# A change to a kernel

A Trainium2 kernel in raw Bass. Each change is traced through the code before it is run; then its result is given, and at the end why.

## The inputs

From the reference program:

~~~python
D_MODEL = 1024
BATCH = 1
SEQ = 512
DEPTH = 1
RWKV_HEADS = 8
RWKV_HEAD = 64
RWKV_W = RWKV_HEADS * RWKV_HEAD
DIFF_HEADS = 4
DIFF_QK = 64
DIFF_V = 2 * DIFF_QK
DIFF_W = DIFF_HEADS * DIFF_V
MIX_W = RWKV_W + DIFF_W
DECAY_LORA = 64
ICLR_LORA = 64
GATE_LORA = 160
RWKV_COLS = [RWKV_W, RWKV_W, RWKV_W, DECAY_LORA, ICLR_LORA, GATE_LORA]
SHIFT_COLS = sum(RWKV_COLS)
DIFF_COLS = [DIFF_HEADS * 2 * DIFF_QK, DIFF_HEADS * 2 * DIFF_QK, DIFF_W]
PROJ_W = SHIFT_COLS + sum(DIFF_COLS)
D_FF = 2816
FFN_RES = 0.5
Q_BLOCK = 128
NORM_EPS = 1e-6
GN_EPS = 64e-5
SUBLN_EPS = 1e-5
_first_inputs = first_inputs
_narrow_inputs = first_inputs
GRID_W = 64
CTX_LEN = 256
D_CONV = 1024
CONV_WIDTH = 31
N_HEADS = 8
QK_NOPE = 128
QK_ROPE = 64
V_DIM = 128
Q_LORA = 384
KV_LORA = 256
ROPE_THETA = 10000.0
ATTN_SCALE = (QK_NOPE + QK_ROPE) ** -0.5
D_FF_2 = ((8 * D_MODEL // 3 + 255) // 256) * 256
EPS = 1e-6
_OFF_Q = 2 * D_CONV
_OFF_KV = _OFF_Q + Q_LORA
_OFF_KR = _OFF_KV + KV_LORA
def setup_inputs(seed=0):
    out = dict(first_inputs(seed))
    for name, value in second_inputs(seed + 1).items():
        if name != "x":
            out[name + "_2"] = value
    for name, value in third_inputs(seed + 2).items():
        if name != "x":
            out[name + "_3"] = value
    return out
def setup_inputs(seed=0):
    import zlib
    import numpy as np
    out = dict(_drawn_inputs(seed))
    spreads = {}
    factors = {'g_q_2': 3.362,
     'g_kv_2': 3.874,
     'ln1_g_3': 2.697,
     'p_3': 5.81,
     'ln1_b_3': 6.504,
     'ple_gate_w_3': 8.0,
     'ple_proj_w_3': 5.798}
    for name, (base, spread) in spreads.items():
        noise = np.random.default_rng([zlib.crc32(name.encode()), seed]).standard_normal(out[name].shape)
        drawn = base * np.exp(spread * noise) if base else spread * noise
        out[name] = __import__('jax').numpy.asarray(drawn.astype(out[name].dtype))
    for name, factor in factors.items():
        out[name] = (out[name] * factor).astype(out[name].dtype)
    return out
~~~

## The kernel

This version passes the check below. Parts that the changes do not touch are left out, as marked.

~~~python
import itertools
from contextlib import ExitStack, contextmanager
import concourse.bass as bass
from concourse import mybir
F32 = mybir.dt.float32
F32R = mybir.dt.float32r
ALU = mybir.AluOpType
ACT = mybir.ActivationFunctionType
AX = mybir.AxisListType
P = 128
SEQ = 512
TT = SEQ // P
CTX = 256
KEYS = CTX + SEQ
D = 1024
DT = D // P
# ... lines 17 to 32 left out
VEC_COLS = [
    ("ffn1_pre_g", 8), ("ffn1_post_g", 8), ("mix_pre_g", 8), ("mix_post_g", 8),
    ("shift_mu", 15), ("w0", 4), ("a0", 4), ("k_k", 4), ("k_a", 4), ("r_k", 4),
    ("gn_w", 4), ("gn_b", 4), ("subln", 1), ("ffn2_pre_g", 8), ("ffn2_post_g", 8), ("lam", 4),
# ... lines 37 to 41 left out
VEC = {}
NVEC = 0
for _name, _n in VEC_COLS:
# ... lines 45 to 51 stand in the diff
class Kit:
    pass
class Pieces:
    def __init__(self, first, rest):
        self.first, self.rest = first, rest
# ... lines 57 to 67 left out
    first = SEM_SETS[_uses[0] % 2]
# ... lines 69 to 77 left out
def macro(nc, first=None, counted=True):
    first = first or MACRO_SETS[_uses[1] % 2]
# ... lines 80 to 83 left out
        def sem(name):
            s = ctx.enter_context(nc.semaphore(f"{name}_{used[0]}", first + used[0]))
            used[0] += 1
            assert first + used[0] <= (MACRO_SETS + SEM_SETS)[1 + (first >= 150)]
            return s
        m.sem = sem
# ... lines 90 to 97 left out
def col(k, name, i=0):
    c = VEC[name] + i
    return k.vecs[:, c:c + 1]
def mat(k, name):
    return k.mats[:, MAT[name], :]
# ... lines 103 to 106 left out
def keep_busy(k, pe, bank, n, cols=slice(0, SEQ)):
    moving = k.mats[:, 0:4, :].rearrange("p m n -> p (m n)")
    for _ in range(n):
        pe.matmul(k.ps[:, bank, cols], mat(k, "ones"), moving[:, cols], start=True, stop=True)
# ... lines 111 to 122 left out
def next_hi(k, act, c):
    act.wait_ge(k.chunk_done, c + 1)
    make_hi(k, act, c + SPLIT)
def next_lo(k, dve, c):
    make_lo(k, dve, c + SPLIT)
# ... lines 128 to 132 left out
def linear(k, n, unroll, entries, evac_act, evac_dve, banks=4, sems=(), pool=None, credits=()):
    g0 = k.chunk
    k.chunk += n
    with stage(k.nc, "acc_free", *sems) as (block, acc_free, *more):
        S = Kit()
        S.acc_free = acc_free
        S.more = more
# ... lines 140 to 181 left out
def dense(k, n_out, kt, h, evac_act, evac_dve, sems=(), banks=4, pool=None, credits=()):
# ... lines 183 to 197 left out
    linear(k, n_out * per, unroll, entries, wrap(evac_act), wrap(evac_dve), banks, sems, pool,
# ... lines 199 to 201 left out
class Background:
    def __init__(self, k, ctx, n, h, banks, evac_act, evac_dve, first=104):
        self.k, self.n, self.h, self.banks = k, n, h, banks
        self.evac_act, self.evac_dve = evac_act, evac_dve
        self.g0, self.at = k.chunk, 0
        k.chunk += n
        self.left, self.passed = (ctx.enter_context(k.nc.semaphore(name, first + i))
                                  for i, name in enumerate(("background_left", "background_passed")))
    def gaps(self, *counts):
        out = []
        for c in counts:
            end = min(8 * self.n, self.at + c)
# ... lines 214 to 224 left out
    def pe(self, pe, gap):
        for s in gap:
            i, t = s // 8, s % 8
            if t == 0:
                pe.wait_ge(self.k.split_ready, self.g0 + i + 1)
                if i >= len(self.banks):
                    pe.wait_ge(self.left, i - len(self.banks) + 1)
# ... lines 232 to 239 left out
    def dve(self, dve, gap):
        for i in self.ended(gap):
            next_lo(self.k, dve, self.g0 + i)
            self.evac_dve(dve, i, self)
# ... lines 244 to 252 left out
    def dve(self, dve, gap):
        pass
# ... lines 255 to 258 left out
def norm(k, src, nt, n, width, eps, gain, dst, shift=None, center=False, scale_x=None):
# ... lines 260 to 262 left out
    with ExitStack() as ctx:
        sq = ctx.enter_context(k.nc.sbuf_tensor(k.name("sq"), [P, 2, n], F32))
# ... lines 265 to 270 left out
        def _(pe):
# ... lines 272 to 275 left out
            for t in range(nt):
                pe.wait_ge(sq_ready, t + 1)
# ... lines 278 to 280 left out
        def _(act):
# ... lines 282 to 284 left out
            for t in range(nt):
                if t >= 2:
                    act.wait_ge(sq_used, t - 1)
                if center:
                    act.wait_ge(centred, t + 1)
                act.activation(sq[:, t % 2, :], src[:, t, :], ACT.Square).then_inc(sq_ready, 1)
            act.wait_ge(sq_used, nt)
            act.activation(rstd[:, 1, :], total, ACT.Ln, bias=k.eps[eps], scale=1.0 / width)               .then_inc(log_ready, 1)
            act.wait_ge(log_ready, 1)
            act.activation(rstd[:, 0, :], rstd[:, 1, :], ACT.Exp, scale=-0.5).then_inc(rstd_ready, 1)
# ... lines 295 to 299 left out
        def _(dve):
            if center:
                dve.wait_ge(mean_ready, 2)
                for t in range(nt):
                    dve.tensor_tensor(src[:, t, :], src[:, t, :], rstd[:, 0, :],
                                      ALU.subtract).then_inc(centred, 1)
            dve.wait_ge(rstd_ready, 1)
# ... lines 307 to 383 left out
        self.k, self.x, self.gain, self.h, self.sq, self.tmp, self.rs = k, x, gain, h, sq, tmp, rs
        self.bank = bank
        self.hi, self.lo, self.sq_ready = m.sem("feed_hi"), m.sem("feed_lo"), m.sem("feed_sq_ready")
# ... lines 387 to 397 left out
        act.activation(self.rs, self.tmp, ACT.Exp, scale=-0.5).then_inc(self.rs_ready, 1)
# ... lines 399 to 430 left out
        self.bank = bank
        self.hi, self.lo, self.sq_ready = m.sem("half_hi"), m.sem("half_lo"), m.sem("half_sq_ready")
# ... lines 433 to 447 left out
        act.activation(self.rs, self.tmp, ACT.Exp, scale=-0.5).then_inc(self.rs_ready, 1)
# ... lines 449 to 474 left out
    def pe_lead(self, pe, g0, outs, between=None):
# ... lines 476 to 501 left out
    def __init__(self, k, m, x, sq, tmp, rs, bank, eps=1e-6):
        self.k, self.x, self.sq, self.tmp, self.rs, self.bank, self.eps = k, x, sq, tmp, rs, bank, eps
        self.sq_ready, self.sq_used = m.sem("factor_sq_ready"), m.sem("factor_sq_used")
# ... lines 505 to 514 left out
        act.activation(self.rs, self.tmp, ACT.Exp, scale=-0.5).then_inc(self.rs_ready, 1)
# ... lines 516 to 540 left out
        self.g0 = k.chunk
        k.chunk += 2 * FFT
        self.gated, self.silu, self.upped = m.sem("gated"), m.sem("silu_ready"), m.sem("upped")
# ... lines 544 to 577 left out
    def dve(self, dve):
        k, rs = self.k, self.feed.rs
        self.feed.dve_ready(dve, self.g0)
        dve.wait_ge(self.feed.rs_ready, 1)
        for i in range(2 * FFT):
            h = i // 2
            if i >= self.feed.chunks:
                next_lo(k, dve, self.g0 + i)
            if i % 2 == 0:
                dve.tensor_tensor(self.sg[:, h % 2, :], k.ps[:, i % 4, :], rs, ALU.mult).then_inc(self.gated, 1)
                if h:
                    self.dve_low(dve, h - 1)
            else:
                dve.tensor_tensor(self.up[:, h % 2, :], k.ps[:, i % 4, :], rs, ALU.mult).then_inc(self.upped, 1)
                dve.wait_ge(self.silu, h + 1)
                dve.wait_ge(self.upped, h + 1)
                dve.tensor_tensor(self.up[:, h % 2, :], self.sg[:, h % 2, :], self.up[:, h % 2, :], ALU.mult)\
                   .then_inc(self.prod, 1)
        self.dve_low(dve, FFT - 1)
# ... lines 597 to 619 left out
    def dve(self, dve, i):
        k, j = self.k, i - 1
        if j < 0 or j >= len(self.tiles):
            return
        f = self.tiles[j]
        if j == 0:
            dve.wait_ge(self.c_ready, 1)
        dve.wait_ge(self.landed[j % 2], 16 * (j // 2 + 1))
        junk = k.ps[:, 6:8, :].rearrange("p a n -> p (a n)")
        if j:
            dve.wait_ge(self.used, self.sums(j))
        if f < 16:
            dve.scalar_tensor_tensor(junk, self.ring[:, j % 2, :], 1.0, self.rows[:, D:2 * D], ALU.mult, ALU.mult,
                                     accum_out=k.mod_c[:, f:f + 1]).then_inc(self.used, 1)
            dve.wait_ge(self.used, self.sums(j) + 1)
        dve.scalar_tensor_tensor(junk, self.ring[:, j % 2, :], 1.0, self.rows[:, 0:D], ALU.mult, ALU.mult,
                                 accum_out=k.mod_x[:, f:f + 1]).then_inc(self.used, 1)
class Normed:
    def __init__(self, k, m, kt, src, gain, x, y, sq, acc, tmp, a, bank, lead=None, src_ready=None,
                 free=(), mod=None):
        self.k, self.kt, self.src, self.gain, self.x, self.y = k, kt, src, gain, x, y
        self.sq, self.acc, self.tmp, self.a, self.bank = sq, acc, tmp, a, bank
        self.lead, self.src_ready, self.free, self.mod = lead, src_ready, free, mod
        self.per = (kt + 7) // 8
        self.g0 = k.chunk
# ... lines 645 to 680 left out
    def act(self, act):
        k = self.k
        last = DT * self.per - 1
# ... lines 684 to 705 left out
        act.activation(self.a, self.tmp, ACT.Exp, scale=-0.5).then_inc(self.a_ready, 1)
# ... lines 707 to 715 left out
    def dve(self, dve):
        for i in range(DT * self.per):
            next_lo(self.k, dve, self.g0 + i)
            if self.mod:
                self.mod.dve(dve, i)
            if i % self.per == 0 and i:
                self.dve_sum(dve, i // self.per - 1)
# ... lines 723 to 862 left out
    def dve(self, dve):
        for i in range(self.cut):
            next_lo(self.k, dve, self.g0 + i)
            self.mod.dve(dve, i)
            if i % self.per == 0 and i:
                self.dve_sum(dve, i // self.per - 1)
        self.dve_sum(dve, self.split - 1)
        for i in range(self.cut, self.n):
            self.mod.dve(dve, i)
# ... lines 872 to 901 left out
        self.g0 = k.chunk
        k.chunk += SHIFTED
        self.left, self.late_ready, self.mixed = m.sem("left_bank"), m.sem("late_ready"), m.sem("mixed")
# ... lines 905 to 936 left out
    def dve(self, dve):
        k, rs = self.k, self.feed.rs
        self.feed.dve_ready(dve, self.g0)
        dve.wait_ge(self.feed.rs_ready, 1)
        for i in range(SHIFTED):
            if i >= self.feed.chunks:
                next_lo(k, dve, self.g0 + i)
            if i >= 2:
                dve.wait_ge(self.mixed, i - 1)
            dve.tensor_tensor(self.pj[:, i % 2, :], k.ps[:, i % 4, :], rs, ALU.mult).then_inc(self.left, 1)
            if i:
                self.dve_mix(dve, i - 1)
        self.dve_mix(dve, SHIFTED - 1)
# ... lines 950 to 998 left out
class DiffAttention:
    JOBS = [(h, i) for h in range(4) for i in range(TT)]
    STEPS = 2 * len(JOBS) + 2
# ... lines 1002 to 1010 left out
    def gaps(self, *counts):
        out = []
        for c in counts:
            end = min(self.STEPS, self.at + c)
# ... lines 1015 to 1052 left out
    def dve(self, dve, gap):
        k, s, st = self.k, self.s, self.st
        for step in gap:
            n = step // 2
            if n >= len(self.JOBS):
                continue
            w = (self.JOBS[n][1] + 1) * P
            if step % 2 == 0:
                e = slice(2 * (n % 2), 2 * (n % 2) + 2)
                dve.wait_ge(self.scores_ready, n + 1)
                dve.tensor_tensor(k.ps[:, 4:6, w - P:w], k.ps[:, 4:6, w - P:w], bcast_mid(mat(k, "after"), 2), ALU.add)\
                   .then_inc(self.masked, 1)
                dve.wait_ge(self.masked, n + 1)
                dve.tensor_reduce(st[:, e, 0:1], k.ps[:, 4:6, 0:w], AX.X, ALU.max).then_inc(self.max_ready, 1)
                dve.wait_ge(self.max_ready, n + 1)
                dve.tensor_scalar(st[:, e, 1:2], st[:, e, 0:1], -0.125, None, ALU.mult).then_inc(self.neg_ready, 1)
            else:
                e = 2 * (n % 2)
                dve.wait_ge(self.exp_ready, 2 * n + 2)
                dve.reciprocal(st[:, e:e + 2, 3:4], st[:, e:e + 2, 2:3]).then_inc(self.rec_ready, 1)
                dve.wait_ge(self.rec_ready, n + 1)
                dve.tensor_tensor(st[:, e + 1, 4:5], st[:, e + 1, 3:4], self.neg_lam, ALU.mult)\
                   .then_inc(self.coef_ready, 1)
                dve.tensor_scalar(s[:, e, 0:w], s[:, e, 0:w], st[:, e, 3:4], None, ALU.mult)\
                   .then_inc(self.p1_ready, 1)
                dve.wait_ge(self.coef_ready, n + 1)
                dve.wait_ge(self.p1_ready, n + 1)
                dve.scalar_tensor_tensor(s[:, e, 0:w], s[:, e + 1, 0:w], st[:, e + 1, 4:5], s[:, e, 0:w],
                                         ALU.mult, ALU.add).then_inc(self.p_ready, 1)
# ... lines 1082 to 1105 left out
def rwkv_prepare(k, rw, v_tok, sig, iclr, kk, sq, th, lora, pc, w65, i65, p65, q65, one65, lora_d, bg):
# ... lines 1107 to 1109 left out
    gaps = bg.gaps(12, 24, 24, 9, 9, 9, 9)
# ... lines 1111 to 1113 left out
    with ExitStack() as ctx:
# ... lines 1115 to 1155 left out
        def _(act):
# ... lines 1157 to 1161 left out
            for n in range(8):
                act.wait_ge(up_done, n + 1)
                act.activation((sig if n < 4 else iclr)[:, n % 4, :], k.ps[:, up_bank(n), :], ACT.Sigmoid,
                               bias=col(k, "w0" if n < 4 else "a0", n % 4)).then_inc(sig_ready, 1)
            for c in range(4):
                act.wait_ge(kk_ready, c + 1)
                act.activation(sq[:, c, :], kk[:, c, :], ACT.Square).then_inc(sq_ready, 1)
            bg.act(act, gaps[1])
            for c in range(4):
                act.wait_ge(clamped, c + 1)
                act.activation(sq[:, c, :], sq[:, c, :], ACT.Ln, scale=float(2 ** 30)).then_inc(log_ready, 1)
            for c in range(4):
                act.wait_ge(log_ready, c + 1)
# ... lines 1175 to 1186 left out
        def _(dve):
            for c in range(4):
                dve.tensor_scalar(kk[:, c, :], key[:, c, :], col(k, "k_k", c), None, ALU.mult).then_inc(kk_ready, 1)
# ... lines 1190 to 1237 left out
class Inverses:
# ... lines 1239 to 1253 left out
    def gp(self, gp, c, l):
        k, split = self.k, self.split
        eye = k.mats[:, MAT["eye"], 0:64]
# ... lines 1257 to 1304 left out
    def dve(self, dve, c, l):
        split = self.split
        for g in range(2):
            x, xt = self.x[g], self.xt(c, g)
            if l == 0:
                dve.wait_ge(self.t_done, self.twelve(c, 0, g))
                dve.tensor_tensor(split(x), split(self.tx[g]), bcast_mid(self.k.mats[:, MAT["eye"], 0:64], self.PAIRS),
                                  ALU.add).then_inc(self.x_added, 1)
                continue
            dve.wait_ge(self.x_done, self.ten(c, l, g))
            if l < self.LEVELS - 1:
                dve.wait_ge(self.x_added, self.added(c, l - 1, g))
                dve.tensor_tensor(x, x, self.tx[g], ALU.add).then_inc(self.x_added, 1)
            if l > 1:
                dve.wait_ge(self.xt_added, self.ten(c, l - 1, g))
            dve.tensor_tensor(xt, xt, self.out[g], ALU.add).then_inc(self.xt_added, 1)
def rwkv_matrices_and_inverses(k, rw, a_t, b_t, v_tok, tri, arb, rv, y, xt, tmp, diff):
# ... lines 1322 to 1324 left out
    last = len(jobs)
    halves = k.mats[:, MAT["halves"], :]
    names = ("mats_ready", "am_ready", "at_ready", "arb_ready", "v_ready", "kept")
    more = ("masked", "t_done", "t_copied", "x_done", "x_added", "xt_added", "xt_begun")
    with stage(k.nc, *names, *more) as (block, mats_ready, am_ready, at_ready, arb_ready, v_ready, kept, *sems):
# ... lines 1330 to 1332 left out
        gaps = diff.gaps(*[1] * 8, *middle * 3, 2, 1, 1, 1, 1, 2)
# ... lines 1334 to 1380 left out
        def _(dve):
            for n, (c, q, T) in enumerate(jobs):
# ... lines 1383 to 1395 left out
                dve.tensor_tensor(arb[:, 2 * c + q, T, :], ps[:, 2 * P + 64:3 * P], halves[:, 64:P],
# ... lines 1397 to 1399 left out
            diff.dve(dve, gaps[last])
            for l in range(1, inv.LEVELS):
                diff.dve(dve, gaps[last + l])
                inv.dve(dve, 3, l)
        @block.scalar
        def _(act):
            for n, (c, q, T) in enumerate(jobs):
                hp, hc = slice(64 * q, 64 * q + 64), slice(c * P + 64 * q, c * P + 64 * q + 64)
# ... lines 1408 to 1413 left out
            for l in range(inv.LEVELS):
                if l:
                    inv.act(act, 3, l)
                diff.act(act, gaps[last + l])
def rwkv_scan_and_finish(k, rw, a_t, pc, v_tok, b_tok, k_tok, xt, arb, rv, y, yd, lam, g_up, g_up_d,
                         s2, r0, u, tmp, sq_d, lg, sq, yg):
    nc = k.nc
    r, gate, bonus, out = rw[:, 3:7, :], rw[:, 7:11, :], rw[:, 11:15, :], rw[:, 3:7, :]
# ... lines 1422 to 1431 stand in the diff
        def rows(j):
            return slice(64 * (j % 2), 64 * (j % 2) + 64)
        def cols(f):
            return slice(256 * f, 256 * f + 256)
        def head(h):
            return h // 2, slice(64 * (h % 2), 64 * (h % 2) + 64), slice(h * 64, h * 64 + 64)
        def beside(pe, j):
            if j:
                pe.wait_ge(bank_left, j)
# ... lines 1441 to 1443 left out
            else:
                c = slice((j - 4) * P, (j - 3) * P)
# ... lines 1446 to 1460 left out
        def _(pe):
            for j in range(8):
# ... lines 1463 to 1505 left out
                mm.then_inc(y_done, 1)
                beside(pe, j)
                if j == 0:
# ... lines 1509 to 1522 stand in the diff
                act.wait_ge(bank_left, c + 1)
                act.activation(sq_d[:, c, :], sq_d[:, c, :], ACT.Ln, bias=k.eps[1e-5], scale=1.0 / P)\
                   .then_inc(diff_log, 1)
# ... lines 1526 to 1528 left out
            for j in range(8):
# ... lines 1530 to 1539 left out
                act.activation(sq_d[:, j, :] if j < 4 else gate[:, j - 4, :], k.ps[:, 7, :], ACT.Copy)\
                   .then_inc(bank_left, 1)
                if j == 1:
                    act.preload_act_table_set("natural_log_exp_and_others")
                if 3 <= j < 7:
                    diff_ln(j - 3)
                if j > 3:
# ... lines 1547 to 1556 stand in the diff
        @block.vector
        def _(dve):
            def add(dst, bank, sem):
                dve.tensor_tensor(dst, dst, k.ps[:, bank, 0:256].rearrange("p (a n) -> p a n", n=64),
# ... lines 1561 to 1568 left out
            def scale_diff(c):
                dve.wait_ge(diff_rs, c + 1)
                dve.scalar_tensor_tensor(yd[:, c, :], yd[:, c, :], lam[:, 6:7], sq_d[:, c, :],
                                         ALU.mult, ALU.mult).then_inc(biased, 1)
            def gated_bias(c):
                dve.wait_ge(bank_left, 5 + c)
                dve.scalar_tensor_tensor(bonus[:, c, :], bonus[:, c, :], col(k, "gn_b", c), gate[:, c, :],
                                         ALU.add, ALU.mult).then_inc(biased, 1)
            dve.memset(s2[:, :, :, :], 0.0).then_inc(zeroed, 1)
            for j in range(8):
                tp, T = rows(j), j // 2
                if j:
                    for f in range(2):
                        dve.wait_ge(as_ready, 2 * j - 1 + f)
                        dve.tensor_tensor(r0[tp, cols(f)], k.ps[tp, AS[f], cols(f)], rv[tp, T, cols(f)], ALU.add)\
                           .then_inc(r0_ready, 1)
# ... lines 1585 to 1590 stand in the diff
                dve.wait_ge(zeroed, 1)
                for q in range(2):
                    hp, o = slice(64 * q, 64 * q + 64), slice(64 * q, 64 * q + 64)
# ... lines 1594 to 1597 left out
                for q in range(2):
                    hp, o = slice(64 * q, 64 * q + 64), slice(64 * q, 64 * q + 64)
                    dve.wait_ge(sum_ready, 2 * j + q + 1)
                    if j:
                        dve.wait_ge(y_done, j)
                    dve.tensor_tensor(s2[hp, (j + 1) % 2, :, o], tmp[hp, :, :],
# ... lines 1604 to 1629 stand in the diff
    q, kk_d, v_d = qkv[:, 0:4, :], qkv[:, 4:8, :], qkv[:, 8:12, :]
    four = lambda name, kb: at(k, name, kb, [P, 4, SEQ])
    v_tok, sig, b_t, a_t, sq = (four(n, kb) for n, kb in (
# ... lines 1633 to 1651 left out
    rwkv_scan_and_finish(k, rw, a_t, pc, v_tok, b_tok, k_tok, xt, arb, rv, y, yd, lam, g_up, g_up_d,
                         at(k, "state", 70, [P, 2, 4, P]), at(k, "r0", 74, [P, 512]), at(k, "u", 76, [P, 512]),
                         at(k, "sum", 78, [P, 4, 64]), four("sq_d", 102), four("lg_y", 54), four("sq_y", 62),
                         four("yg", 86))
# ... lines 1656 to 1660 left out
    sg, up, sq = (at(k, n, kb + o, [P, 2, SEQ]) for n, o in (("sg", 0), ("up", 4), ("sq", 8)))
# ... lines 1662 to 1666 left out
    sg, up, sq, acc, a, rs = block_rings(k, 126)
    first, rest_hi, rest_lo = parts(k, "mid", 62, 8), at(k, "mid_rest_hi", 0, [P, FFT - 8, SEQ], F32R), \
# ... lines 1669 to 1759 left out
    sg, up, sq, acc, a, rs = block_rings(k)
# ... lines 1761 to 1822 left out
def first_block(k, x, vecs, mats, x_t, lora_d, g_up_d):
    nc = k.nc
    with nc.sbuf_tensor("arena_place", [P, 144 * 256], F32):
        rw, qkv, hm = at(k, "rw", 0, [P, 15, SEQ]), at(k, "qkv", 38, [P, 12, SEQ]), parts(k, "hm", 62, DT)
        rs = first_feed_forward(k, x, vecs, mats, x_t, rw, hm)
        def dve_evac(dve, i, bg):
            dve.wait_ge(k.chunk_done, bg.g0 + i + 1)
            dve.tensor_tensor(qkv[:, i, :], bg.bank(i), rs, ALU.mult).then_inc(bg.left, 1)
# ... lines 1831 to 1860 left out
    for i, (m, scale, g) in enumerate(((modx, 8, "g_mix"), (modc, 8, "g_mix"), (modx, 32, "g_ffn"))):
        dve.scalar_tensor_tensor(gains[:, i * DT:(i + 1) * DT], m[:, scale:scale + DT], 1.0,
                                 k.vecs[:, VEC[g]:VEC[g] + DT], ALU.add, ALU.mult).then_inc(made, 1)
class Shift:
# ... lines 1865 to 1870 left out
    def act_hi(self, act, t):
        act.wait_ge(self.val_ready, t + 1)
        act.activation(self.h[0][:, t, :], self.val(t), ACT.Identity, bias=self.shift(t)).then_inc(self.hi, 1)
# ... lines 1874 to 1891 left out
        g0 = k.chunk
# ... lines 1893 to 1995 left out
def latent_heads(k, hx, hc, qa, kv, kr, kr_odd, q_parts, kv_parts, qn, qr, kn, vt, table, sq, rs_q, rs_kv, turned,
# ... lines 1997 to 1999 left out
    bank = lambda o: k.ps[:, ring[o % 6], :]
# ... lines 2001 to 2003 left out
    with macro(k.nc) as m:
# ... lines 2005 to 2010 left out
        g0 = k.chunk
# ... lines 2012 to 2021 left out
        def finished(mm, o):
# ... lines 2023 to 2042 left out
        def _(pe):
            def swap(n):
# ... lines 2045 to 2367 left out
def second_block(k, x, rs, modx, modc, gains, ctx_d, rope_d):
# ... lines 2369 to 2372 left out
    scratch, gates = at(k, "scratch", 22, [P, 2 * KEYS + 6 * SEQ]), at(k, "gates", 40, [P, 16, SEQ])
    with nc.sbuf_tensor("attention_place", [P, 144 * 256], F32):
        sq, val, sg = (at(k, n, kb, [P, 2, SEQ]) for n, kb in (("sq", 140), ("val", 132), ("sg", 128)))
# ... lines 2376 to 2403 left out
    sq, rs_c, tmp = at(k, "conv_sq", 22, [P, 4, SEQ]), at(k, "conv_factor", 30, [P, SEQ]), at(k, "conv_log", 32, [P, SEQ])
# ... lines 2405 to 2413 left out
        g0 = k.chunk
# ... lines 2415 to 2570 left out
    sg, up, sq, acc, a, _ = block_rings(k)
# ... lines 2572 to 2586 left out
        g0 = k.chunk
# ... lines 2588 to 2755 left out
def norm_tiles(k, tiles, gain, scale, eps, ones="ones", bg=Idle(), slices=0, place=None):
    n_tiles = len(tiles)
    assert n_tiles % 4 == 0
    with ExitStack() as ctx:
        sb = lambda n: ctx.enter_context(k.nc.sbuf_tensor(k.name(n), [P, 4, SEQ], F32))
        sq, lg, rs = place or (sb("sq"), sb("lg"), sb("rs"))
        block, sq_ready, sum_ready, log_ready, rs_ready, done = ctx.enter_context(
            stage(k.nc, "sq_ready", "sum_ready", "log_ready", "rs_ready", "done"))
        gaps = bg.gaps(*[slices] * (n_tiles // 4))
# ... lines 2765 to 2808 left out
def branches_front(k, h, qkv, pool_in, mix, k_tok, v_tok, beta, nbeta, g, egc, ekg, egl, mix_d, mix_saved):
# ... lines 2810 to 2812 left out
    pre, sq = at(k, "pre", 117, [P, 4, SEQ + 3]), at(k, "norm_sq", 125.25, [P, 2, SEQ])
# ... lines 2814 to 2821 left out
    pool_chunk, g0 = b0 + 1 + POOL_AT, b0 + 26
# ... lines 2823 to 2827 left out
    both = (slice(0, 64), slice(64, P))
    by_pair = lambda ap: ap.rearrange("p c a -> p (c a)")
    steps = list(itertools.accumulate(w.bit_length() - 1 for w in POOLS))
    with macro(k.nc, 107) as m:
        ba_kept, pre_ready, tap_done, silu_done = (m.sem(n) for n in ("ba_kept", "pre_ready", "tap_done", "silu_done"))
        sq_ready, sum_ready, log_ready, rs_ready, normed = (
            m.sem(n) for n in ("sq_ready", "sum_ready", "log_ready", "rs_ready", "normed"))
# ... lines 2835 to 3029 left out
                dve.tensor_tensor(d[:, i, 0:16], src[:, pad:pad + 16], k.mats[:, MAT["count"], 16 * i:16 * i + 16],
                                  ALU.mult).then_inc(plus, 1)
# ... lines 3032 to 3103 left out
    both = (slice(0, 64), slice(64, P))
# ... lines 3105 to 3119 left out
        gaps = [bg.gaps(1, 1)[:] for n in range(2)] + [bg.gaps(1, 1, 2, 1, 2) for n in range(2, units)]
# ... lines 3121 to 3273 left out
class Centred:
    def __init__(self, k, m, x, sq, mean, rs, eps):
        self.k, self.x, self.sq, self.mean, self.rs, self.eps = k, x, sq, mean, rs, eps
        self.mean_done, self.mean_ready, self.centred = m.sem("mean_done"), m.sem("mean_ready"), m.sem("centred")
        self.sq_ready, self.sq_used = m.sem("ln_sq_ready"), m.sem("ln_sq_used")
        self.logged, self.rs_ready = m.sem("ln_log"), m.sem("ln_rs")
    def pe_mean(self, pe, t, bank):
        mm = pe.matmul(self.k.ps[:, bank, :], mat(self.k, "ones"), self.x[:, t, :], start=t == 0, stop=t == DT - 1)
        if t == DT - 1:
            mm.then_inc(self.mean_done, 1)
    def pe_square(self, pe, r, t, bank):
        pe.wait_ge(self.sq_ready, DT * r + t + 1)
        pe.matmul(self.k.ps[:, bank, :], mat(self.k, "ones"), self.sq[:, t % 2, :], start=t == 0, stop=t == DT - 1)\
          .then_inc(self.sq_used, 1)
    def act_mean(self, act, r, bank):
        act.wait_ge(self.mean_done, r + 1)
        act.activation(self.mean, self.k.ps[:, bank, :], ACT.Copy, scale=1.0 / D).then_inc(self.mean_ready, 1)
    def act_square(self, act, r, t):
        n = DT * r + t
        act.wait_ge(self.centred, n + 1)
        if n >= 2:
            act.wait_ge(self.sq_used, n - 1)
        act.activation(self.sq[:, t % 2, :], self.x[:, t, :], ACT.Square).then_inc(self.sq_ready, 1)
# ... lines 3297 to 3301 left out
        act.activation(self.rs, self.rs, ACT.Exp, scale=-0.5).then_inc(self.rs_ready, 1)
    def dve_centre(self, dve, t):
        dve.tensor_tensor(self.x[:, t, :], self.x[:, t, :], self.mean, ALU.subtract).then_inc(self.centred, 1)
def delta_scan_and_close(k, q, key, k_tok, v_tok, xt, attn, beta, egc, egl, o, gate, h, mix_d, p_d, out, bg, slices):
# ... lines 3306 to 3310 left out
    mixes = at(k, "mix_a", 80, [P, 6, SEQ]), at(k, "mix_b", 96, [P, 2, SEQ])
    mix = [mixes[t // 6][:, t % 6, :] for t in range(DT)]
    half = FF3T // 2
    mid = parts(k, "mid3", 80, half)
    relu, sq = at(k, "relu", 64, [P, 4, SEQ]), at(k, "ln_sq", 72, [P, 2, SEQ])
# ... lines 3316 to 3319 left out
    both = (slice(0, 64), slice(64, P))
# ... lines 3321 to 3324 left out
    o_at = lambda j: o[:, :, 64 * j:64 * j + 64]
    heads = lambda ap: ap.rearrange("p (h n) -> p h n", n=64)
    gaps = bg.gaps(*slices * 8)
    g0 = k.chunk
# ... lines 3329 to 3341 left out
    with macro(k.nc, 150) as m, ExitStack() as ctx:
        (seen_added, seen_sum, shift_ready, front_shifted, back_shifted, all_added, tail_sq, sq_added, tail_mean,
         tail_power, mean_ready, square_ready, var_ready, factor, tail_centred, pe_centred) = (
            ctx.enter_context(k.nc.semaphore("tail_" + n, 107 + i)) for i, n in enumerate(tail))
# ... lines 3346 to 3350 left out
        mix_in, gated, merged, o_hi, o_lo = (m.sem(n) for n in ("mix_in", "gated", "merged", "o_hi", "o_lo"))
# ... lines 3352 to 3366 left out
        def _(sp):
            for j in range(8):
                if j == 6:
                    sp.wait_ge(s_done, 6)
                    sp.dma_start(mixes[0][:, :, :], mix_d[:, 0:6, :]).then_inc(mix_in, 16)
                    sp.wait_ge(r0_ready, 2)
                    sp.dma_start(mixes[1][:, :, :], mix_d[:, 6:8, :]).then_inc(mix_in, 16)
# ... lines 3374 to 3384 left out
            sp.wait_ge(mix_in, 32)
            sp.wait_ge(stored, 16 * DT)
        @m.block.tensor
        def _(pe):
# ... lines 3389 to 3438 left out
                            mm.then_inc(k.chunk_done, 1)
            def chunk(c, hp, bank):
                for t in range(DT):
# ... lines 3442 to 3448 stand in the diff
                if i >= 4:
                    pe.wait_ge(x_out, i - 3)
                chunk(g0 + i, (oh, ol), i % 4)
# ... lines 3452 to 3553 left out
        def _(act):
            def gates(gap):
                bg.act(act, gap)
                if bg.ended(gap):
                    act.preload_act_table_set("natural_log_exp_and_others")
            def head_factor(j):
# ... lines 3560 to 3562 left out
                act.activation(ors[:, :], o_sum, ACT.Ln, bias=k.eps[1e-6], scale=1.0 / P).then_inc(olog, 1)
                act.wait_ge(olog, j + 1)
                act.activation(ors[:, :], ors[:, :], ACT.Exp, scale=-0.5).then_inc(ors_ready, 1)
            act.preload_act_table_set("natural_log_exp_and_others")
            for j in range(8):
                gates(gaps[3 * j])
                if j:
                    head_factor(j - 1)
                gates(gaps[3 * j + 1])
                act.wait_ge(o_done, j + 1)
# ... lines 3573 to 3583 stand in the diff
                    act.wait_ge(p_in, 16)
                    act.activation(ph[:, :, :], p[:, :, :], ACT.Copy).then_inc(p_hi, 1)
            def keep_p(f):
# ... lines 3587 to 3591 left out
            for t in range(DT):
                ln.act_square(act, 0, t)
                if t == 3:
                    next_hi(k, act, gp0)
            ln.act_factor(act, 0, 7)
            for t in range(DT):
# ... lines 3598 to 3600 left out
                if t == 5:
                    next_hi(k, act, gp0 + 1)
            for half_no in range(2):
                c = gm + 2 * half * half_no
                for i in range(half):
                    n = half * half_no + i
                    next_hi(k, act, c + i)
# ... lines 3608 to 3611 left out
                    act.activation(relu[:, n % 4, :], relu[:, n % 4, :], ACT.Square).then_inc(relu_sq, 1)
# ... lines 3613 to 3617 left out
            def tail_square(t):
# ... lines 3619 to 3622 left out
                act.activation(squares[:, t, :], x[:, t, :], ACT.Square).then_inc(tail_sq, 1)
# ... lines 3624 to 3640 left out
            act.activation(square, k.ps[:, 1, :], ACT.Square, scale=1.0 / D).then_inc(square_ready, 1)
            act.wait_ge(var_ready, 1)
            act.activation(rs[:, :], square, ACT.Ln, bias=k.eps[1e-5]).then_inc(factor, 1)
            act.wait_ge(factor, 1)
            act.activation(rs[:, :], rs[:, :], ACT.Exp, scale=-0.5).then_inc(factor, 1)
            for n, t in enumerate(leaving):
                act.wait_ge(last_scaled, n + 1)
                act.activation(x[:, t, :], x[:, t, :], ACT.Identity, bias=col(k, "ln2_b", t)).then_inc(last_ready, 1)
        @m.block.vector
        def _(dve):
            def head_norm(j):
                dve.wait_ge(ors_ready, j + 1)
                dve.wait_ge(o_kept, j + 1)
                dve.scalar_tensor_tensor(o_at(j), o_at(j), col(k, "o_norm"), heads(ors[:, :]), ALU.mult, ALU.mult)\
                   .then_inc(onormed, 1)
            for j in range(8):
# ... lines 3657 to 3670 left out
                bg.dve(dve, gaps[3 * j + 1])
                if j < 7:
                    dve.wait_ge(s_done, j + 1)
# ... lines 3674 to 3697 stand in the diff
                dve.wait_ge(half_out, n + 1)
                dve.scalar_tensor_tensor(x[:, f, :], h[1][:, f, :].bitcast(F32), ALPHA, x[:, f, :], ALU.mult,
                                         ALU.add).then_inc(x_out, 1)
            for i in range(DT):
                next_lo(k, dve, g0 + i)
# ... lines 3703 to 3711 left out
            next_lo(k, dve, gp0)
            dve.wait_ge(ln.rs_ready, 1)
            dve.wait_ge(ln.centred, DT)
            feed.dve_val(dve, 0)
            for t in range(DT):
# ... lines 3717 to 3719 left out
                if t == 5:
                    next_lo(k, dve, gp0 + 1)
# ... lines 3722 to 3795 left out
            def centre(first, end):
                some = x[:, first:end, :]
                dve.tensor_tensor(some, some, bcast_mid(mean[:, :], end - first), ALU.add).then_inc(tail_centred, 1)
# ... lines 3799 to 3807 left out
            for t in leaving:
# ... lines 3809 to 3812 left out
                dve.scalar_tensor_tensor(x[:, t, :], k.ps[:, banks[t], :] if t in banks else x[:, t, :],
                                         col(k, "ln2_g", t), rs[:, :], ALU.mult, ALU.mult).then_inc(last_scaled, 1)
    k.nc.gpsimd.sem_clear(range(107, 107 + len(tail)))
def deltanet(k, qkv, h, pool_in, gate, mix_d, p_d, out):
    nc = k.nc
    q, key, v = by_chunk(qkv, 0), by_chunk(qkv, 1), qkv[:, 16:24, :]
    with ExitStack() as ctx:
# ... lines 3820 to 3823 left out
        def act_evac(act, i, bg):
            if i == 0:
                act.wait_ge(mix_saved, 16)
            if i < 8:
                act.activation(gate[:, i, :], bg.bank(i), ACT.Silu).then_inc(bg.left, 1)
            else:
                act.activation(bg.bank(i), bg.bank(i), ACT.Sigmoid).then_inc(bg.passed, 1)
        def dve_evac(dve, i, bg):
            if i >= 8:
                dve.wait_ge(bg.passed, i - 7)
                dve.tensor_tensor(gate[:, i - 8, :], gate[:, i - 8, :], bg.bank(i), ALU.mult).then_inc(bg.left, 1)
        k_tok, v_tok = at(k, "k_tok", 80, [P, 8, SEQ]), at(k, "v_tok", 96, [P, 8, SEQ])
        branches_front(k, h, qkv, pool_in, gate, k_tok, v_tok, beta, nbeta, g, egc, ekg, egl, mix_d, mix_saved)
        bg = Background(k, ctx, 16, h, (6, 7), act_evac, dve_evac)
# ... lines 3838 to 3851 left out
def bass_three_blocks(nc, wstream, vecs, mats, x_t, lora, g_up, c_rows, wmod, ctx_t, rope_t, p_t, out):
# ... lines 3853 to 3860 left out
    with ExitStack() as ctx:
        sb = lambda n, s, d=F32: ctx.enter_context(nc.sbuf_tensor(n, s, d))
        k.ps = ctx.enter_context(nc.psum_tensor("ps", [P, 8, 512], F32))
# ... lines 3864 to 3867 left out
        k.chunk_done, k.hi_ready, k.split_ready = (
            ctx.enter_context(nc.semaphore(n, 252 + i)) for i, n in enumerate(("chunk_done", "w_hi_ready", "w_split")))
# ... lines 3870 to 3872 left out
        k.eps = {e: k.epsb[:, i:i + 1] for i, e in enumerate((1e-6, 64e-5, 1e-5, 10.397207708399179))}
# ... lines 3874 to 3881 left out
        with stage(nc, "stream_end") as (block, _):
            @block.sync
            def _(sp):
                last = k.chunk
                for s in range(RAW):
                    sp.wait_ge(k.landed[s], 16 * len(range(s, last, RAW)))
# ... lines 3888 to 3918 left out
def _matrices():
    import numpy as np
    i, j = np.arange(P)[:, None], np.arange(P)[None, :]
    same = i // 64 == j // 64
    m = {
# ... lines 3924 to 3930 stand in the diff
    a, b = np.arange(P)[:, None] % 64, np.arange(64)[None, :]
    m["eye"] = np.concatenate([a == b, a > b], 1)
    m["halves"] = np.concatenate([a < b, a <= b], 1)
# ... lines 3934 to 4037 left out
~~~

## The check

Each version is built for the chip and then run in the instruction-level simulator with its race detector on. The run must end, and the outputs must be finite and agree with the reference within bounds. A version can fail by a data race, a semaphore race, a deadlock, NaN or inf, wrong values, a read of memory that it has not written, or a refusal by the build. The simulator fills memory that was never written with NaN and refuses most reads of bytes that still belong to an earlier tile.

## Change 1, to the kernel above

~~~diff
--- before.py
+++ after.py
@@ -45,7 +45,7 @@
     VEC[_name] = NVEC
     NVEC += _n
 MATS = ["ident", "ones", "ones64", "strict", "incl", "strictT", "after",
-        "eye", "fold0", "fold1", "fold2", "swap", "count", "halves"]
+        "eye", "fold0", "fold1", "fold2", "swap", "count", "halves", "centre64"]
 MAT = {n: i for i, n in enumerate(MATS)}
 HALF = SEQ // 2
 HALVES = (slice(0, HALF), slice(HALF, SEQ))
@@ -1422,10 +1422,10 @@
     with macro(nc, first=104, counted=False) as m:
         (zeroed, as_ready, r0_ready, u_done, u_ready, s_done, sum_ready, s_ready, y_done, y_half, y_ready,
          loaded, sig_ready, squared, bank_full, bank_left, diff_log, diff_rs, biased,
-         mean_done, centred, sq_ready, var_done, log_ready, rstd_ready, gated, normed, finished) = (m.sem(n) for n in (
+         centred, sq_ready, var_done, log_ready, rstd_ready, gated, normed, finished) = (m.sem(n) for n in (
              "zeroed", "as_ready", "r0_ready", "u_done", "u_ready", "s_done", "sum_ready", "s_ready", "y_done",
              "y_half", "y_ready", "loaded", "sig_ready", "squared", "bank_full", "bank_left", "diff_log", "diff_rs",
-             "biased", "mean_done", "centred", "sq_ready", "var_done", "log_ready", "rstd_ready", "gated",
+             "biased", "centred", "sq_ready", "var_done", "log_ready", "rstd_ready", "gated",
              "normed", "finished"))
         block = m.block
         AS, U = (0, 5), (1, 6)
@@ -1509,14 +1509,15 @@
                     keep_busy(k, pe, 3, 1)
             pe.wait_ge(y_ready, 8)
             for c in range(4):
-                pe.matmul(k.ps[:, c, :], mat(k, "ones64"), y[:, c, :], start=True, stop=True)\
-                  .then_inc(mean_done, 1)
+                pe.matmul(k.ps[:, c, :], mat(k, "centre64"), y[:, c, :], start=True, stop=True).then_inc(centred, 1)
             for c in range(4):
                 pe.wait_ge(sq_ready, c + 1)
-                pe.matmul(k.ps[:, (4, 5, 6, 0)[c], :], mat(k, "ones64"), sq[:, c, :], start=True, stop=True)\
+                if c == 3:
+                    pe.wait_ge(bank_left, 8)
+                pe.matmul(k.ps[:, 4 + c, :], mat(k, "ones64"), sq[:, c, :], start=True, stop=True)\
                   .then_inc(var_done, 1)
-            pe.wait_ge(bank_left, 8)
-            keep_busy(k, pe, 7, 9)
+            pe.wait_ge(gated, 1)
+            keep_busy(k, pe, 0, 5)
         @block.scalar
         def _(act):
             def diff_ln(c):
@@ -1547,10 +1548,10 @@
                     diff_exp(j - 4)
             for c in range(4):
                 act.wait_ge(centred, c + 1)
-                act.activation(sq[:, c, :], y[:, c, :], ACT.Square).then_inc(sq_ready, 1)
+                act.activation(sq[:, c, :], k.ps[:, c, :], ACT.Square).then_inc(sq_ready, 1)
             for c in range(4):
                 act.wait_ge(var_done, c + 1)
-                act.activation(lg[:, c, :], k.ps[:, (4, 5, 6, 0)[c], :], ACT.Ln, bias=k.eps[64e-5], scale=1.0 / 64)\
+                act.activation(lg[:, c, :], k.ps[:, 4 + c, :], ACT.Ln, bias=k.eps[64e-5], scale=1.0 / 64)\
                    .then_inc(log_ready, 1)
                 act.wait_ge(log_ready, c + 1)
                 act.activation(sq[:, c, :], lg[:, c, :], ACT.Exp, scale=-0.5).then_inc(rstd_ready, 1)
@@ -1585,6 +1586,7 @@
                     add_y(j - 1)
                 if j >= 5:
                     scale_diff(j - 5)
+                    gated_bias(j - 5)
                 if j == 7:
                     break
                 dve.wait_ge(s_done, j + 1)
@@ -1604,26 +1606,19 @@
                                       pc[hp, :, j:j + 1].broadcast_to([64, 4, 64]), ALU.mult)\
                        .then_inc(s_ready, 1)
             add_y(7)
-            gated_bias(0)
-            for c in range(4):
-                dve.wait_ge(mean_done, c + 1)
-                dve.scalar_tensor_tensor(y[:, c, :], k.ps[:, c, :], -1.0 / 64, y[:, c, :], ALU.mult, ALU.add)\
-                   .then_inc(centred, 1)
             for c in range(4):
                 dve.wait_ge(centred, c + 1)
                 dve.wait_ge(bank_left, 5 + c)
-                dve.scalar_tensor_tensor(yg[:, c, :], y[:, c, :], col(k, "gn_w", c), gate[:, c, :],
+                dve.scalar_tensor_tensor(yg[:, c, :], k.ps[:, c, :], col(k, "gn_w", c), gate[:, c, :],
                                          ALU.mult, ALU.mult).then_inc(gated, 1)
-                if c:
-                    gated_bias(c)
+            scale_diff(3)
+            gated_bias(3)
             for c in range(4):
                 dve.wait_ge(rstd_ready, c + 1)
                 dve.wait_ge(gated, c + 1)
                 dve.tensor_tensor(yg[:, c, :], yg[:, c, :], sq[:, c, :], ALU.mult).then_inc(normed, 1)
-                if c == 3:
-                    scale_diff(3)
                 dve.wait_ge(normed, c + 1)
-                dve.wait_ge(biased, (4, 5, 6, 7)[c])
+                dve.wait_ge(biased, 8)
                 dve.tensor_tensor(out[:, c, :], yg[:, c, :], bonus[:, c, :], ALU.add).then_inc(finished, 1)
 def mixer(k, rw, qkv, yd, bg, rs, lora_d, g_up_d):
     nc = k.nc
@@ -3442,7 +3437,7 @@
                     mm = products(k, pe, c, k.ps[:, bank, :], hp[0][:, t, :], hp[1][:, t, :], t * P,
                                   t == 0, t == DT - 1)
                 mm.then_inc(k.chunk_done, 1)
-            keep_busy(k, pe, 0, 12)
+            keep_busy(k, pe, 0, 5)
             lead(g0, o_lo, (oh, ol), (0, 1))
             for i in range(2, DT):
                 pe.wait_ge(k.split_ready, g0 + i + 1)
@@ -3573,11 +3568,16 @@
                 act.activation(osq[:, :].rearrange("p (b n) -> p b n", b=2), o_new, ACT.Square).then_inc(osq_ready, 1)
                 act.activation(o_at(j).rearrange("p (b a) n -> p b a n", b=2),
                                o_new.rearrange("p b (a n) -> p b a n", n=64), ACT.Copy).then_inc(o_kept, 1)
-                gates(gaps[3 * j + 2])
+                if j < 7:
+                    gates(gaps[3 * j + 2])
             head_factor(7)
+            next_hi(k, act, bg.g0 + bg.n - 1)
             for t in range(DT):
-                act.wait_ge(merged, t + 1)
+                act.wait_ge(merged, 2 if t < 6 else t - 3)
                 act.activation(oh[:, t, :], o[:, t, :], ACT.Copy).then_inc(o_hi, 1)
+                if t == 6:
+                    bg.evac_act(act, bg.n - 1, bg)
+                    act.preload_act_table_set("natural_log_exp_and_others")
             for i in range(DT):
                 next_hi(k, act, g0 + i)
                 if i == 2:
@@ -3674,24 +3674,39 @@
                     dve.wait_ge(decayed, j + 1)
                     s = s2[:, (j + 1) % 2, :, :]
                     dve.tensor_tensor(s, s, added, ALU.add).then_inc(s_ready, 1)
-                bg.dve(dve, gaps[3 * j + 2])
-            dve.wait_ge(bg.left, bg.n)
+                    bg.dve(dve, gaps[3 * j + 2])
+            def gate_tiles(first, end, c):
+                some = o[:, first:end, c]
+                dve.tensor_tensor(some, some, gate[:, first:end, c], ALU.mult).then_inc(gated, 1)
+            def mix_tiles(first, end, c):
+                some = o[:, first:end, c]
+                dve.tensor_tensor(some, some, mixes[first // 6][:, first % 6:first % 6 + end - first, c], ALU.add)\
+                   .then_inc(merged, 1)
+            front, last = slice(0, 448), slice(448, SEQ)
+            dve.wait_ge(bg.left, bg.n - 1)
             dve.wait_ge(onormed, 7)
-            for t in range(DT):
-                dve.tensor_tensor(o[:, t, 0:448], o[:, t, 0:448], gate[:, t, 0:448], ALU.mult).then_inc(gated, 1)
+            gate_tiles(0, 6, front)
+            gate_tiles(6, 7, front)
+            dve.wait_ge(mix_in, 32)
+            dve.wait_ge(gated, 1)
+            mix_tiles(0, 6, front)
             head_norm(7)
             dve.wait_ge(onormed, 8)
-            dve.tensor_tensor(o_at(7), o_at(7), gate[:, :, 448:512], ALU.mult).then_inc(gated, 1)
-            dve.wait_ge(gated, DT + 1)
-            dve.wait_ge(mix_in, 32)
-            def merge_tile(t):
-                dve.tensor_tensor(o[:, t, :], o[:, t, :], mix[t], ALU.add).then_inc(merged, 1)
-            merge_tile(0)
+            gate_tiles(0, 7, last)
+            dve.wait_ge(gated, 3)
+            mix_tiles(0, 6, last)
+            mix_tiles(6, 7, slice(0, SEQ))
             for t in range(DT):
-                if t + 1 < DT:
-                    merge_tile(t + 1)
                 dve.wait_ge(o_hi, t + 1)
                 dve.tensor_tensor(ol[:, t, :], o[:, t, :], oh[:, t, :].bitcast(F32), ALU.subtract).then_inc(o_lo, 1)
+                if t == 3:
+                    next_lo(k, dve, bg.g0 + bg.n - 1)
+                if t == 6:
+                    bg.evac_dve(dve, bg.n - 1, bg)
+                    dve.wait_ge(bg.left, bg.n)
+                    gate_tiles(7, DT, slice(0, SEQ))
+                    dve.wait_ge(gated, 4)
+                    mix_tiles(7, DT, slice(0, SEQ))
             def residual(n, f, bank):
                 dve.scalar_tensor_tensor(x[:, f, :], h[0][:, f, :].bitcast(F32), ALPHA, k.ps[:, bank, :], ALU.mult,
                                          ALU.add).then_inc(half_out, 1)
@@ -3924,7 +3939,7 @@
         "ident": i == j, "ones": np.ones((P, P)), "ones64": same,
         "strict": same & (i < j), "incl": same & (i <= j), "strictT": same & (i > j),
         "after": np.where(j > i, NEG, 0.0),
-        "swap": (i ^ 16) == j,
+        "swap": (i ^ 16) == j, "centre64": (i == j) - same / 64.0,
         "count": np.ones((P, 1)) * np.concatenate(
             [1.0 / np.minimum(np.arange(1, 17), w) for w in POOLS] + [np.zeros(64)])[None, :],
     }
~~~

### Trace

1. Hunks in order.
 - `MATS` gains "centre64" as a 15th matrix.
 - The RWKV scan macro loses `mean_done`.
 - PE applies centre64 into banks 0-3 and increments `centred`. Variances go to banks 4-7, and the filler goes to bank 0 after `gated` 1.
 - ACT squares from PSUM, and Ln reads bank 4+c.
 - DVE: `gated_bias(j - 5)` joins the scan loop, the mean subtraction goes, `yg` reads PSUM, and `biased` is awaited at 8.
 - Delta filler goes from 12 to 5.
 - ACT delays background chunk 15 and changes its `merged` waits.
 - DVE gates and merges in blocks, with tile 7 last.
 - `_matrices` defines centre64.

2. Matrix. `(i == j) - same / 64.0` is boolean minus float, so it is a float array: 63/64 on the diagonal, -1/64 elsewhere in the 64-block, symmetric. `lhsT.T @ y` is then y minus its head mean. This equals the removed `-1.0 / 64` times the ones64 sum, plus y. Growth is 512 bytes per partition. The loading and stacking lines are left out; the name is in both the list and the dict.

3. Removed DVE subtraction. It wrote y in place. Does anything still expect centred y? The Square reads `k.ps[:, c, :]` and `yg` reads `k.ps[:, c, :]`, so both moved. The variance matmul reads sq. No later reader of y is printed.

4. PE banks. Centre matmuls follow `y_ready` 8, as the old mean matmuls did, in the same banks 0-3. Variance c=0..2 uses banks 4, 5, 6 as before. Variance c=3 moves to bank 7, which ACT evacuates eight times with `bank_left`. `pe.wait_ge(bank_left, 8)` comes first, so the eighth copy has finished. The filler in bank 0 needs ACT's Square and DVE's `yg` for c=0 to be done. PE has passed `sq_ready` 4 and waits `gated` 1, whose first increment is `yg` c=0. Both readers are closed.

5. ACT and DVE both read bank c after `centred` c+1. Is that a conflict? Neither writes, so no value depends on their order inside the program. The Trainium skill's PSUM page does warn that ScalarE-read with VectorE-read on one bank and quadrant collides on silicon. At c=0 ACT waits for `centred` 1, and DVE for `centred` 1 and `bank_left` 5, which ACT posted earlier. Nothing separates the two reads of bank 0, and the same holds for c=1..3. On a chip this is a real hazard. For the check, the question is whether its race detector counts two reads as a bank conflict; that is not shown. It remains the largest open risk.

6. sq reuse. ACT writes sq[c] with Square, PE reads it and posts `var_done`, then Exp overwrites sq[c] after `var_done` c+1. DVE reads it after `rstd_ready` c+1. Ordered.

7. Could `gated_bias(j - 5)` inside the scan block? At j=5 it waits `bank_left` 5. The preceding `scale_diff(0)` waits `diff_rs` 1, from `diff_exp(0)` in ACT's j=4 trip, placed after that trip's bank copy, which is `bank_left` 5. At j=6 the pair is `diff_rs` 2 and `bank_left` 6; at j=7 it is 3 and 7. Each new wait is implied by an existing one. gate[:, c] is the copy that posts `bank_left` 5+c, so the data is there.

8. `biased`: scale_diff(0..2) and gated_bias(0..2) give 6, then scale_diff(3) and gated_bias(3) give 8, all issued before the loop that waits 8. scale_diff(3) needs `diff_rs` 4, from ACT's j=7 trip, before the Squares. No cycle. `yg` has one PSUM input, a pointer scalar and an SBUF tensor, which is legal for DVE.

9. Delta, skipped gap. ACT and DVE both skip gaps[23], while PE's part is unchanged. The replacement handles chunk 15: `next_hi`, `next_lo`, `evac_act`, `evac_dve`. Whether gaps[23] ends any other chunk depends on `slices`, which is left out. No verdict is taken from it.

10. Does the chunk-15 delay lock anything? ACT's next_hi waits for chunk 15's completion; PE's chunk 15 needs `left` 14, supplied before. DVE's next_lo comes at t=3 after `o_hi` 4, with ACT's hi already issued ahead of t=0. At t=6 ACT copies tile 6, then runs Sigmoid, making `passed` 8. DVE waits `passed` 15-7=8. It multiplies gate[:, 7] and `left` becomes 16, matching `bg.left, bg.n`. Then gating makes `gated` 4 and mixing makes `merged` 4. ACT's t=7 waits `merged` 4. DVE's t=7 then waits `o_hi` 8. The chain is acyclic.

11. `gated` in order: tiles 0-5 front 1, tile 6 front 2, tiles 0-6 last 3, tile 7 whole 4. Waits: 1 before the front mix, 3 before the last mix and tile 6, 4 before tile 7. VectorE's queue is strict FIFO, and all increments come from it. `merged`: 1, 2, 3, 4. ACT waits 2 for t=0..5, 3 at t=6, 4 at t=7, all matching.

12. Columns and bytes. Front is 0:448, after `onormed` 7; last is 448:512, after `onormed` 8; tile 7 whole comes later still. Mix slices: first=0 takes mixes[0][0:6], first=6 takes mixes[1][0:1], first=7 takes mixes[1][1:2]. `mix_in` 32 counts both DMAs in full. `left` 15 covers gates 0-6, of which chunk 14 is DVE's own.

13. Bank 7 now holds chunk 15 longer. The merge chunks use banks i % 4, the lead uses 0 and 1, and the filler uses 0. DVE posts `o_lo` 8 after the evacuation. Where `oh`, `ol` and `gate` lie is left out; an overlap of early oh writes with gate tile 7 cannot be judged.

14. Weighing: every traced count, bank release and column range closes. The riskiest new access is the shared read of banks 0-3 by ACT and DVE; `centred` orders both behind PE's write, and `gated` 1 with `sq_ready` orders the next write to bank 0. A bank-conflict report would be the first failure if reads count. The forecast is a pass, with that reservation.

Verdict before the run: it passes the check (chance of passing: 66 in 100).

### Result

The version failed with a data race.

~~~text
PsumBankConflict: PSUM bank conflict (core 0): DVE READ(ps) and the earlier Activation READ(ps) both use PSUM bank 0, partitions 0-31, and nothing orders them: the earlier instruction is Activation instruction #461 and engine DVE is only synchronized with Activation instructions through #458.
Prior Instruction I-7780 : ACT Activation wait:S[centred_19]>=1 out=[dt.float32@sq_y_59_7289_set:[[2048, 128], [1, 512]]] in=[dt.float32@ps_set:[[4096, 128], [1, 512]], 0, 1, 0] func=ActivationFunctionType.Square  update:S[sq_ready_20]++1
Current Instruction I-7958 : DVE TensorScalarPtr wait:S[bank_left_15]>=5 out=[dt.float32@yg_60_7290_set:[[2048, 128], [1, 512]]] in=[dt.float32@ps_set:[[4096, 128], [1, 512]], dt.float32@vecs_set+67:[[600, 128], [1, 1]], dt.float32@rw_1_49_set+3584:[[7680, 128], [1, 512]]] op0=AluOpType.mult reverse0=False op1=AluOpType.mult reverse1=False apply_transpose=False is_tensor_scalar_addr=False is_scalar_tensor_tensor=True is_tensor_tensor_scan=False negate_second_output=False  update:S[gated_24]++1
~~~

## Trying a fix

Step 5 found this fault: Activation #461, I-7780, is the bank 0 Square behind `centred` 1, and DVE's I-7958 is `yg` for c=0. DVE knows Activation only through #458. `sq_ready` c+1 must precede each `yg` read; the Squares never wait for DVE, so that direction is safe.

~~~diff
--- before.py
+++ after.py
@@ -1609,4 +1609,5 @@
             for c in range(4):
                 dve.wait_ge(centred, c + 1)
+                dve.wait_ge(sq_ready, c + 1)
                 dve.wait_ge(bank_left, 5 + c)
                 dve.scalar_tensor_tensor(yg[:, c, :], k.ps[:, c, :], col(k, "gn_w", c), gate[:, c, :],
~~~

Each Square posts `sq_ready` on completion, and DVE now waits for that count before it reads the same bank, for all four banks. ACT's Squares depend only on `centred` and earlier work, so no cycle forms, and `gated` 1 still releases bank 0 to the filler. The variance banks 4 to 7 are not read by DVE here. The remaining risk is a fault hidden behind this one, in left-out matrix loading or in the placement of the delta buffers. Chance of passing: 83 in 100.

The patched version passed the check.

The run confirms that ordering each `yg` read after its bank's Square removes the conflict and that no other fault stops the check; the patched version was not run on a chip. It cures the fault, keeps the whole change and gives up only the overlap of the two reads. "The Squares never wait for DVE" is true of direct waits only: `centred` follows PE's wait for `y_ready` 8. An `act.wait_ge(gated, c + 1)` before each Square would order them the other way.

## Why change 1 failed

Two engines that touch one PSUM bank in the same quadrant need an order between them even when both only read. The message reports exactly such a pair, and the Trainium skill's PSUM page includes reads against reads in its collision rule. Before the change ACT squared `y` in SBUF and only DVE read the means in PSUM.

A chip is exposed too (not run): the same page measured this pairing raising `PSUM_COLLISION`, with colliding readers mostly getting wrong data.

The trace in hindsight. Step 5 found the exact pair and cited the page, then left the pair open with "whether its race detector counts two reads as a bank conflict; that is not shown". The check's text names a data race and does not say whether two reads count, so that clause is true as far as it goes; but the page states the rule for reads against reads, and that was ground enough to forecast a failure before the run. Step 14 then let "`centred` orders both behind PE's write" outweigh it; that line orders readers after the writer, not against each other. Step 3 had the two moved operands side by side, "The Square reads `k.ps[:, c, :]` and `yg` reads `k.ps[:, c, :]`", and asked only about stale data.

Step 5's clause that ACT posted `bank_left` 5 earlier is true but bears on the gate copy only. Step 7's order for the j=4 trip rests on the printed `diff_exp(j - 4)` standing after the `bank_left` copy, and holds. The trace named no second definite fault, and the patched version showed none in the check.

To carry over. When a change moves an operand from SBUF to PSUM, list every access to that bank and its 32-partition quadrants. Any two accesses from different engines that share a bank and a quadrant need an order, direct or through another engine's waits, even if both only read. A semaphore from the common producer does not order its two consumers.
